# A change to a kernel

A Trainium2 kernel in raw Bass. Each change is traced through the code before it is run; then its result is given, and at the end why.

## The inputs

From the reference program:

~~~python
D_MODEL = 1024
BATCH = 1
SEQ = 128
DEPTH = 2
DEC_BATCH = 1
DEC_SEQ = 512
PAST_LEN = 128
GRID_W = 64
HEAD_DIM = 64
N_Q_HEADS = 8
N_KV_HEADS = 2
Q_PER_KV = N_Q_HEADS // N_KV_HEADS
ATTN_W = N_Q_HEADS * HEAD_DIM
KV_W = N_KV_HEADS * HEAD_DIM
WINDOW = 128
BLOCK = 128
ATTN_SCALE = 0.125
ROPE_THETA = 10000.0
NEG = -1e30
RWKV_HEADS = 4
RWKV_W = RWKV_HEADS * HEAD_DIM
DECAY_RANK = 64
ICLR_RANK = 64
GATE_RANK = 128
SHIFT_WIDTH = 3
DECAY_SCALE = 0.6065306597126334
GN_EPS = 64e-5
RWKV_IN_W = 3 * RWKV_W + GATE_RANK + 2 * DECAY_RANK + 2 * ICLR_RANK
RWKV_SPLITS = (RWKV_W, 2 * RWKV_W, 3 * RWKV_W, 3 * RWKV_W + GATE_RANK,
               3 * RWKV_W + GATE_RANK + 2 * DECAY_RANK)
FNET_GROUPS = 4
FNET_W = FNET_GROUPS * HEAD_DIM
MIX_W = ATTN_W + RWKV_W + FNET_W
IN_W = ATTN_W + 2 * KV_W + RWKV_IN_W + FNET_W
IN_SPLITS = (ATTN_W, ATTN_W + KV_W, ATTN_W + 2 * KV_W, ATTN_W + 2 * KV_W + RWKV_IN_W)
D_FF = -(-8 * D_MODEL // (3 * 256)) * 256
RMS_EPS = 1e-6
~~~

The reference program's inputs, by name, type and shape:

~~~text
x_prompt: float32 [1, 128, 1024]
x_sample: float32 [1, 512, 1024]
cache_k: float32 [1, 2, 128, 2, 64]
cache_v: float32 [1, 2, 128, 2, 64]
state_rwkv: float32 [1, 2, 2, 4, 64, 64]
c: float32 [1, 1024]
c_ctx: float32 [1024]
w_ada: float32 [2, 1024, 6144]
b_ada: float32 [2, 6144]
norm_mix_g: float32 [2, 1024]
norm_ffn_g: float32 [2, 1024]
w_in: float32 [2, 1024, 2176]
w_out: float32 [2, 1024, 1024]
attn_sink: float32 [2, 8]
rwkv_shift_w: float32 [2, 3, 1152]
rwkv_w0: float32 [2, 2, 256]
rwkv_w_up: float32 [2, 2, 64, 256]
rwkv_a0: float32 [2, 2, 256]
rwkv_a_up: float32 [2, 2, 64, 256]
rwkv_g_up: float32 [2, 128, 256]
rwkv_k_k: float32 [2, 256]
rwkv_k_a: float32 [2, 256]
rwkv_r_k: float32 [2, 4, 64]
rwkv_ln_g: float32 [2, 256]
rwkv_ln_b: float32 [2, 256]
ffn_w_in: float32 [2, 1024, 5632]
ffn_w_out: float32 [2, 2816, 1024]
norm_final_g: float32 [1024]
~~~

## The kernel

This version passes the check below. Parts that the changes do not touch are left out, as marked.

~~~python
import math
import numpy as np
import concourse.bass as bass
from concourse import mybir
from contextlib import ExitStack
D = 1024
NC_ = 128
NL = 512
T = NL + NC_
DEPTH = 2
KT = D // 128
DFF = 2816
FT = DFF // 128
HD = 64
IN_W = 2176
CH = 64
NCH = T // CH
LCH = NL // CH
DECAY = 0.6065306597126334
GN_EPS = 64e-5
# ... lines 21 to 48 stand in the diff
        tot[i % SLOTS] += 16 * DMAS[kind]
        out.append(tot[i % SLOTS])
    return out, tot
# ... lines 52 to 61 stand in the diff
    o += [("q", 0), ("q", 1), ("swap", 0), ("q", 2), ("swap", 1), ("q", 3), ("swap", 2),
          ("k", 0), ("swap", 3), ("v", 0), ("swap", 4), ("fn", 0), ("kvT", 0), ("fn", 1)]
    def prep(t):
# ... lines 65 to 70 left out
    o += prep(0) + [("ft1", i) for i in range(5)] + [("ft2", 0), ("ft2", 1)] + attn(ATT_A)
# ... lines 72 to 80 left out
ITEMS = item_order()
ITEM_AT = {x: i for i, x in enumerate(ITEMS)}
NITEM = len(ITEMS)
# ... lines 84 to 106 left out
        for hf in ((0, 1) if d == 0 else (1, 0)):
# ... lines 108 to 134 left out
class Signal:
    def __init__(self, sem, per_layer, primed=0):
        self.sem, self.per, self.made, self.primed = sem, per_layer, 0, primed
# ... lines 138 to 140 left out
    def upto(self, l, n):
        assert n + self.primed > 0
        return l * self.per + n + self.primed
# ... lines 144 to 149 left out
        self.eng, self.sem, self.per, self.n, self.l, self.most = eng, sem, per_layer, 0, 0, 0
# ... lines 151 to 156 left out
def build(nc, I, O):
# ... lines 158 to 163 left out
    with ctx:
# ... lines 165 to 167 left out
        def sig(name, per, primed=0):
            s = Signal(ctx.enter_context(nc.semaphore(name)), per, primed)
            signals[name] = s
            return s
        def sem(name):
            return ctx.enter_context(nc.semaphore(name))
        x = sb("x", [128, KT, T])
        h = sb("h", [128, KT, T])
        ring = sb("ring", [128, SLOTS, SLOT_W])
# ... lines 177 to 179 left out
        masks = sb("masks", [128, 2, 256])
        lvl = sb("lvl", [128, 2, 6, 128])
        attmask = sb("attmask", [128, 512])
        mats = sb("mats", [128, 5, 128])
        reset = sb("reset", [128, T])
        lora = sb("lora", [128, 3, 256])
        prow = sb("prow", [NPR, 128])
        par = sb("par", [128, NPR])
        cvec = sb("cvec", [128, 24])
        csil = sb("csil", [128, KT, 2])
        csil_s = sb("csil_s", [128, 16])
        mod = sb("mod", [128, 48, 2])
        gain = sb("gain", [128, 3, KT, 2])
        sink = sb("sink", [128, 8])
# ... lines 194 to 203 left out
        kcT = sb("kcT", [128, 128])
        ckv = sb("ckv", [128, 2, 128])
        kvout = sb("kvout", [128, 128])
        ident, swapm, onesD, ones64, mean64 = (mats[:, i, :] for i in range(5))
# ... lines 208 to 213 left out
        kt = mixv(8320, T)
        vtok = mixv(8960, T)
        uf = rows(9600, 2)
        S2 = rows(10880, 2)
        CC = rows(12160, 2)
# ... lines 219 to 223 left out
        hid = rows(0, FT)
        PB = 16006
# ... lines 226 to 236 left out
        rope = mix[:, PB:PB + 1024].rearrange("p (a t) -> p a t", a=2)
        Z = mix[:, PB:PB + 2560].rearrange("p (a t) -> p a t", a=5)
# ... lines 239 to 243 left out
        xin = mix[:, 0:5 * D].rearrange("p (a t) -> p a t", a=5)
        crow = mix[0:24, 5 * D:5 * D + 128]
        yout = mix[:, 0:2 * D].rearrange("p (a t) -> p a t", a=2)
# ... lines 247 to 257 stand in the diff
        h_scaled = sig("h_scaled", 2 * KT)
        h_ready = sig("h_ready", 2 * KT)
        gain_ready = sig("gain_ready", 2)
        ada_done = sig("ada_done", 24)
        par_ready = sig("par_ready", 1, primed=1)
# ... lines 263 to 266 left out
        rot_done = sig("rot_done", 5, primed=1)
# ... lines 268 to 305 left out
        xT_ps, xT_sb, c_ready = sem("xT_ps"), sem("xT_sb"), sem("c_ready")
# ... lines 307 to 314 left out
        def taken(e, l, name, settled=None):
            i = ITEM_AT[name]
            e.wait_ge(acc_free[i % 2].sem, acc_free[i % 2].upto(l, i // 2 + 1))
            if settled:
                settled()
        def layer_before(e, l, settled=None):
            for f in acc_free:
                e.wait_ge(f.sem, f.upto(l, 0))
            if settled:
                settled()
        PLAN = state_plan()
        block = ctx.enter_context(nc.Block())
        @block.sync
# ... lines 328 to 348 stand in the diff
                for j in range(3):
                    prm(PR_SHIFT + 9 * j, 9, I["rwkv_shift_w"][l, j])
# ... lines 351 to 353 left out
                prm(PR_KK, 2, I["rwkv_k_k"][l])
                prm(PR_KA, 2, I["rwkv_k_a"][l])
# ... lines 356 to 378 stand in the diff
                    def src(w, c0, n_):
                        return w[l, :, c0:c0 + n_].rearrange("(k p) c -> p k c", p=128)
                    if kind == "ada":
                        e.dma_start(dst, src(I["w_ada"], 256 * i, 256)).then_inc(done(16), 16)
                    elif kind == "rw":
                        w_ = 256 if i < 4 else 128
                        e.dma_start(dst[:, :, 0:w_], src(I["w_in"], 768 + 256 * i, w_)).then_inc(done(16), 16)
                    elif kind == "q":
                        for j in range(2):
# ... lines 388 to 403 stand in the diff
                        for g in range(2):
                            e.dma_start(dst[64 * g:64 * g + 64, 0:4, :],
                                        wo[l, 256 * g:256 * g + 256, c0:c0 + 256].rearrange(
                                            "(k p) c -> p k c", p=64)).then_inc(done(16), 16)
                        e.dma_start(dst[:, 4:8, :], wo[l, 512:1024, c0:c0 + 256].rearrange(
                            "(k p) c -> p k c", p=128)).then_inc(done(16), 16)
                    elif kind == "f1":
                        for g in range(2):
# ... lines 412 to 419 stand in the diff
                dst = O["y_s"][0, 128 * t:128 * t + 128, :] if t < 4 else O["y_p"][0]
                e.dma_start(dst, yout[:, t % 2, :]).then_inc(y_stored[t % 2], 16)
            e.wait_ge(y_stored[0], 48)
            e.wait_ge(y_stored[1], 32)
        @block.gpsimd
        def _(e):
# ... lines 426 to 431 stand in the diff
            nc.gpsimd.memset(eps[:, 1:2], 1e-12).then_inc(mn_zero, 1)
            nc.gpsimd.memset(eps[:, 2:3], GN_EPS).then_inc(mn_zero, 1)
            e.wait_ge(mn_zero, 5)
            e.wait_ge(xT_ps, 11)
            with e.Fori(0, DEPTH) as l:
                own.l, own.n = l, 0
                layer_before(e, l, settled)
# ... lines 439 to 441 left out
                e.wait_ge(ld_rope.sem, ld_rope.upto(l, 16))
                settled()
                for r in range(5):
                    dst = qt[:, r, 0:NL] if r < 4 else kt[:, 0:NL]
                    e.wait_ge(rot_raw.sem, rot_raw.upto(l, r + 1))
                    settled()
                    nc.gpsimd.tensor_tensor(dst, raw[:, r % 2, 0:NL], rope[:, 0, :], MUL).then_inc(rot_cos(), 1)
# ... lines 449 to 451 left out
                def prep(t):
                    e.wait_ge(conv_out.sem, conv_out.upto(l, 9))
                    settled()
                    e.wait_ge(acc_ready.sem, acc_ready.upto(l, ITEM_AT[("w", t, 0)] + 1))
# ... lines 456 to 478 left out
                for t in range(2):
# ... lines 480 to 486 left out
                    settled()
                e.wait_ge(kv_stored.sem, kv_stored.upto(l, 32))
                settled()
            assert own.most == POOL_CHAIN, own.most
        @block.tensor
# ... lines 492 to 499 stand in the diff
                        e.wait_ge(xT_sb, n - 1)
                    for k in range(4):
# ... lines 502 to 508 stand in the diff
                def begin(name):
                    i, lat, cx = acc_item(name)
                    e.wait_ge(acc_free[i % 2].sem, acc_free[i % 2].upto(l, i // 2))
                    return lat, cx
                def chunk(name):
                    n = CHUNK_AT[name]
                    e.wait_ge(w_ready[n % SLOTS].sem, w_ready[n % SLOTS].upto(l, READY[n]))
                    return ring[:, n % SLOTS, :]
                def both(lat, cx, w, k, n, v):
                    mm(lat[:, :], w, v[:, 0:NL], start=(k == 0), stop=(k == n - 1))
                    return mm(cx[:, 0:NC_], w, v[:, NL:T], start=(k == 0), stop=(k == n - 1))
                def norm(which):
                    lat, cx = begin(("norm", which))
                    for k in range(KT):
                        e.wait_ge(sq_ready.sem, sq_ready.upto(l, which * KT + k + 1))
                        last = both(lat, cx, onesD, k, KT, S2[:, k % 2, :])
                        last.then_inc(sq_used() if k < KT - 1 else acc_ready(), 1)
                def ada(i):
                    w = chunk(("ada", i))[:, 0:2048].rearrange("p (k c) -> p k c", k=KT)
                    bank = ps[4] if i < 8 else ps[5]
                    for g in range(2):
                        mt = 2 * i + g
                        for k in range(KT):
                            last = mm(bank[:, 2 * mt:2 * mt + 2], w[:, k, 128 * g:128 * g + 128], csil[:, k, :],
                                      start=(k == 0), stop=(k == KT - 1))
                    last.then_inc(ada_done(), 1)
                def gemm(name, w):
                    lat, cx = begin(name)
                    which = 1 if name[0] in ("gate", "up") else 0
                    for k in range(KT):
                        if name in (("rw", 0), ("gate", 0)):
# ... lines 540 to 551 stand in the diff
                    return [w[:, k, 128 * g:128 * g + 128] for k in range(KT)]
                def swap(r):
                    lat, cx = begin(("swap", r))
                    e.wait_ge(rot_raw.sem, rot_raw.upto(l, r + 1))
                    mm(lat[:, :], swapm, raw[:, r % 2, 0:NL], start=True, stop=True).then_inc(acc_ready(), 1)
                nada = [8]
                def two_ada():
                    ada(nada[0])
                    ada(nada[0] + 1)
                    nada[0] += 2
                for m in range(9):
                    gemm(("rw", m), cols(("rw", m // 2), m % 2))
                    if m % 2 == 1 or m == 8:
                        two_ada()
                for j in range(4):
                    gemm(("q", j), cols(("q", j // 2), j % 2))
                    if j >= 1:
# ... lines 569 to 577 stand in the diff
                lat, cx = begin(("kvT", 0))
                taken(e, l, ("v", 0))
# ... lines 580 to 587 stand in the diff
                    for kind, which, src in (("w", 0, 7), ("a", 1, 8)):
                        for d in range(2):
                            lat, cx = begin((kind, t, d))
                            both(lat, cx, lora[64 * d:64 * d + 64, which, 128 * t:128 * t + 128], 0, 1,
                                 ush[64 * d:64 * d + 64, src, :]).then_inc(acc_ready(), 1)
                    lat, cx = begin(("kk", t))
                    e.wait_ge(kk_sq.sem, kk_sq.upto(l, t + 1))
                    both(lat, cx, ones64, 0, 1, e01[:, 0, :]).then_inc(acc_ready(), 1)
                    lat, cx = begin(("bonus", t))
                    e.wait_ge(rk_prod.sem, rk_prod.upto(l, t + 1))
                    both(lat, cx, ones64, 0, 1, e01[:, 1, :]).then_inc(acc_ready(), 1)
# ... lines 599 to 611 stand in the diff
                        taken(e, l, ("ft1", 3))
                        taken(e, l, ("ft1", 4))
                    for t in range(4):
                        mm(lat[:, :], Z[:, t, 256 * f:256 * f + 128], tc_[:, 512 * t:512 * t + 512],
# ... lines 616 to 623 stand in the diff
                    def scores(n):
                        b, i = seq[n]
                        j, g = i % 4, i // 4
# ... lines 627 to 629 left out
                        at = 0
                        for kind, t in key_tiles(b):
                            src = kcT[rowsl, :] if kind == "cache" else kt[rowsl, 128 * t:128 * t + 128]
                            last = mm(lat[:, at:at + 128], q, src, start=True, stop=True)
                            at += 128
                        last.then_inc(acc_ready(), 1)
# ... lines 636 to 662 left out
                    def out_transposes():
# ... lines 664 to 669 left out
                        last.then_inc(acc_ready(), 1)
# ... lines 671 to 686 left out
                def recurrence(ht, items_before, heads_before):
# ... lines 688 to 692 left out
                    for d in range(2):
                        tr(ps[7][:, 128 * d:128 * d + 128], s0in[:, d, :], ident).then_inc(s0_ps(), 1)
                    for g, group in enumerate(GROUPS):
# ... lines 696 to 730 left out
                        for lv in range(1, 6):
                            at = gb + (lv - 1) * ng
# ... lines 733 to 784 left out
                        for (p, d, t, hf, ck) in chain_steps(group):
# ... lines 786 to 800 left out
                            if needs_state(ck, d):
                                mm(ps[2 * p][:, 384:512], MN[:, p, 0, hf, :], S, start=True, stop=True).then_inc(
# ... lines 803 to 814 left out
                for t in range(2):
                    lat, cx = begin(("mean", t))
                    both(lat, cx, mean64, 0, 1, ush[:, 2 + t, :]).then_inc(acc_ready(), 1)
                for t in range(2):
                    lat, cx = begin(("var", t))
                    e.wait_ge(ysq_ready.sem, ysq_ready.upto(l, t + 1))
                    both(lat, cx, mean64, 0, 1, e01[:, t, :]).then_inc(acc_ready(), 1)
                for t in range(2):
                    lat, cx = begin(("g", t))
                    both(lat, cx, lora[:, 2, 128 * t:128 * t + 128], 0, 1, ush[:, 6, :]).then_inc(acc_ready(), 1)
# ... lines 825 to 830 left out
                for m in range(KT):
                    w = cols(("wo", m // 2), m % 2)
                    lat, cx = begin(("out", m))
                    for n, k in enumerate((0, 1, 2, 3, 6, 7, 4, 5)):
                        if m == 0 and k in (4, 5):
                            taken(e, l, ("g", k - 4))
                        last = both(lat, cx, w[k], n, KT, src_of[k])
                    last.then_inc(acc_ready(), 1)
                norm(1)
                for i in range(FT):
                    w = cols(("f1", i), 0)
# ... lines 842 to 853 stand in the diff
            for k in range(KT):
                e.wait_ge(sq_ready.sem, sq_ready.upto(DEPTH, k + 1))
                mm(lat[:, :], onesD, S2[:, k % 2, 0:NL], start=(k == 0), stop=(k == KT - 1))
                mm(cx[:, 0:NC_], onesD, S2[:, k % 2, NL:T], start=(k == 0), stop=(k == KT - 1)).then_inc(
                    sq_used.sem if k < KT - 1 else acc_ready.sem, 1)
            e.wait_ge(h_scaled.sem, h_scaled.upto(DEPTH, KT))
            for t in range(5):
                for g in range(2):
# ... lines 862 to 864 left out
                    for k in range(4):
                        last = tr(ps[4 + n % 4][:, 128 * k:128 * k + 128],
                                  h[:, 4 * g + k, 128 * t:128 * t + 128], ident)
                last.then_inc(yT_ps, 1)
        @block.scalar
# ... lines 870 to 885 stand in the diff
                        taken(e, l, ("out", k))
                    if k >= 2:
                        e.wait_ge(sq_used.sem, sq_used.upto(l, which * (KT - 1) + k - 1))
                    act(S2[:, k % 2, :], x[:, k, :], ACT.Square).then_inc(sq_ready(), 1)
            def norm_root(l, which):
                i, lat, cx = acc_item(("norm", which))
                e.wait_ge(acc_ready.sem, acc_ready.upto(l, i + 1))
# ... lines 893 to 902 left out
            with e.Fori(0, DEPTH) as l:
                def ready(name):
                    i, lat, cx = acc_item(name)
                    e.wait_ge(acc_ready.sem, acc_ready.upto(l, i + 1))
                    return acc_free[i % 2], lat, cx
                layer_before(e, l)
# ... lines 909 to 916 stand in the diff
                e.wait_ge(pads_zero.sem, pads_zero.upto(l, 1))
                for m in range(9):
                    free, lat, cx = ready(("rw", m))
                    if m >= 2:
                        e.wait_ge(conv_out.sem, conv_out.upto(l, m - 1))
                    act(raw[:, m % 2, 1:513], lat[:, :], ACT.Copy)
                    act(raw[:, m % 2, 514:642], cx[:, 0:NC_], ACT.Copy)
                    w1 = par[:, PR_SHIFT + 9 + m:PR_SHIFT + 10 + m]
                    act(ush[:, m, 0:NL], lat[:, :], ACT.Copy, scale=w1)
                    act(ush[:, m, NL:T], cx[:, 0:NC_], ACT.Copy, scale=w1).then_inc(free(), 1)
                for r, name in enumerate((("q", 0), ("q", 1), ("q", 2), ("q", 3), ("k", 0))):
                    free, lat, cx = ready(name)
                    sc = 0.125 if r < 4 else 1.0
                    dst = qt[:, r, NL:T] if r < 4 else kt[:, NL:T]
                    if r < 2:
                        e.wait_ge(conv_out.sem, conv_out.upto(l, 9))
                    else:
                        e.wait_ge(rot_cos.sem, rot_cos.upto(l, r - 1))
                        e.wait_ge(acc_ready.sem, acc_ready.upto(l, ITEM_AT[("swap", r - 2)] + 1))
                    act(raw[:, r % 2, 0:NL], lat[:, :], ACT.Copy, scale=sc).then_inc(rot_raw(), 1)
                    act(dst, cx[:, 0:NC_], ACT.Copy, scale=sc).then_inc(free(), 1)
                free, lat, cx = ready(("v", 0))
                act(KK[:, 0:NL], lat[:, :], ACT.Copy)
                act(KK[:, NL:T], cx[:, 0:NC_], ACT.Copy).then_inc(free(), 1)
                def fcopy(f):
                    free, lat, cx = ready(("fn", f))
                    act(uf[:, f, 0:NL], lat[:, :], ACT.Copy)
                    act(uf[:, f, NL:T], cx[:, 0:NC_], ACT.Copy).then_inc(free(), 1)
                fcopy(0)
# ... lines 946 to 951 stand in the diff
                act(ush[:, 7, :], ush[:, 7, :], ACT.Tanh).then_inc(lora_in(), 1)
                fcopy(1)
                def prep(t):
                    for kind, slot0 in (("w", None), ("a", 6)):
                        for d in range(2):
                            free, lat, cx = ready((kind, t, d))
                            bias = par[:, (PR_W0 if kind == "w" else PR_A0) + 2 * d + t:
                                       (PR_W0 if kind == "w" else PR_A0) + 2 * d + t + 1]
                            dst = S2[:, d, :] if kind == "w" else h[:, 6 + d, :]
                            act(dst[:, 0:NL], lat[:, :], ACT.Sigmoid, bias=bias)
                            act(dst[:, NL:T], cx[:, 0:NC_], ACT.Sigmoid, bias=bias).then_inc(free(), 1)
                    e.wait_ge(kk_raw.sem, kk_raw.upto(l, t + 1))
                    act(e01[:, 0, :], KK, ACT.Square).then_inc(kk_sq(), 1)
                    free, lat, cx = ready(("kk", t))
                    act(e01[:, 0, 0:NL], lat[:, :], ACT.Sqrt, bias=eps[:, 1:2])
                    act(e01[:, 0, NL:T], cx[:, 0:NC_], ACT.Sqrt, bias=eps[:, 1:2]).then_inc(free(), 1)
                    free, lat, cx = ready(("bonus", t))
                    act(e01[:, 1, 0:NL], lat[:, :], ACT.Copy)
                    act(e01[:, 1, NL:T], cx[:, 0:NC_], ACT.Copy).then_inc(free(), 1)
# ... lines 971 to 977 left out
                for t in range(5):
                    free, lat, cx = ready(("ft1", t))
                    act(Z[:, t, :], lat[:, :], ACT.Copy).then_inc(free(), 1)
                for f in range(2):
                    free, lat, cx = ready(("ft2", f))
                    act(uf[:, f, 0:NL], lat[:, :], ACT.Copy)
                    act(uf[:, f, NL:T], cx[:, 0:128], ACT.Copy).then_inc(free(), 1)
                def attention(blocks, done):
# ... lines 986 to 993 left out
                    def ptcopy(n):
# ... lines 995 to 999 left out
                        act(PT[:, m % 2, 0:w], ps[4 + m % 2][:, 0:w], ACT.Copy).then_inc(pt_sb(), 1)
                    for bi, b in enumerate(blocks):
# ... lines 1002 to 1009 left out
                        free, lat, cx = ready(("oT", b))
                        act(qt[:, :, 128 * b:128 * b + 128], lat[:, :].rearrange("p (j t) -> p j t", j=4),
                            ACT.Copy).then_inc(free(), 1)
                attention(ATT_A, 0)
                def recurrence(ht):
# ... lines 1015 to 1019 left out
                    for g, group in enumerate(GROUPS):
# ... lines 1021 to 1023 left out
                        for n, (p, d, t) in enumerate(group):
                            e.wait_ge(tok_ps.sem, tok_ps.upto(l, base + n + 1))
                            act(W1A[p][:, :, 64:128], ps[2 * p][:, 0:128].rearrange("p (a t) -> p a t", a=2), ACT.Copy)
                            act(TOK[p], ps[2 * p][:, 128:512].rearrange("p (a t) -> p a t", a=3),
                                ACT.Copy).then_inc(tok_sb(), 1)
                        for lv in range(5):
                            for n, (p, d, t) in enumerate(group):
                                e.wait_ge(xt_ps.sem, xt_ps.upto(l, gb + lv * ng + n + 1))
                                act(Xi[p], ps[2 * p + 1][:, 256:512].rearrange("p (a t) -> p a t", a=2),
                                    ACT.Copy).then_inc(xt_sb(), 1)
                        for n, (p, d, t) in enumerate(group):
                            e.wait_ge(w1_ps.sem, w1_ps.upto(l, base + n + 1))
                            act(W1A[p][:, :, 0:64], ps[2 * p][:, 0:128].rearrange("p (a t) -> p a t", a=2),
                                ACT.Copy).then_inc(w1_sb(), 1)
                        for n, (p, d, t) in enumerate(group):
                            e.wait_ge(ug_ps.sem, ug_ps.upto(l, base + n + 1))
                            act(UG[p], ps[2 * p + 1][:, 256:512].rearrange("p (a t) -> p a t", a=2),
                                ACT.Copy).then_inc(ug_sb(), 1)
# ... lines 1042 to 1044 left out
                    act(stout, ps[6][:, 0:256].rearrange("p (a t) -> p a t", a=2), ACT.Copy).then_inc(fin_sb(), 1)
# ... lines 1046 to 1052 left out
                for t in range(2):
                    free, lat, cx = ready(("var", t))
                    act(e01[:, t, 0:NL], lat[:, :], ACT.Sqrt, bias=eps[:, 2:3])
                    act(e01[:, t, NL:T], cx[:, 0:NC_], ACT.Sqrt, bias=eps[:, 2:3]).then_inc(free(), 1)
# ... lines 1057 to 1061 left out
                for i in range(FT):
                    i_, lat, cx = acc_item(("gate", i))
                    e.wait_ge(acc_ready.sem, acc_ready.upto(l, i_ + 1))
                    act(hid[:, i, 0:NL], lat[:, :], ACT.Sigmoid)
                    act(hid[:, i, NL:T], cx[:, 0:NC_], ACT.Sigmoid).then_inc(hid_sig(), 1)
# ... lines 1067 to 1071 left out
            e.wait_ge(acc_ready.sem, acc_ready.upto(DEPTH, 1))
            act(rot[:, 0:NL], ps[0][:, :], ACT.Sqrt, bias=eps[:, 0:1])
            act(rot[:, NL:T], ps[2][:, 0:NC_], ACT.Sqrt, bias=eps[:, 0:1]).then_inc(acc_free[0].sem, 1)
            for t in range(5):
# ... lines 1076 to 1078 left out
                for g in range(2):
                    n = 2 * t + g
                    last = act(yout[:, t % 2, 512 * g:512 * g + 512], ps[4 + n % 4][:, :], ACT.Copy)
                last.then_inc(yT_sb, 1)
        @block.vector
        def _(e):
            own = Own(e, dve_own, DVE_CHAIN)
# ... lines 1086 to 1095 stand in the diff
                                       ADD, MUL).then_inc(gain_ready(), 1)
                e.wait_ge(gain_ready.sem, gain_ready.upto(l, which + 1))
            def norm_scale(l, which, n, per_stream):
                taken(e, l, ("norm", which))
                own.after(V.reciprocal(rot, rot))
                for k in range(KT):
                    for s, (a, b) in enumerate(STREAMS):
# ... lines 1103 to 1106 left out
            with e.Fori(0, DEPTH) as l:
                own.l, own.n = l, 0
                def ready(name):
                    i, lat, cx = acc_item(name)
                    e.wait_ge(acc_ready.sem, acc_ready.upto(l, i + 1))
                    return acc_free[i % 2], lat, cx
                e.wait_ge(par_ready.sem, par_ready.upto(l, 1))
                e.wait_ge(ada_done.sem, ada_done.upto(l, 8))
# ... lines 1115 to 1128 left out
                e.wait_ge(ld_rope.sem, ld_rope.upto(l, 16))
                for r in range(5):
                    free, lat, cx = ready(("swap", r))
                    dst = qt[:, r, 0:NL] if r < 4 else kt[:, 0:NL]
                    e.wait_ge(rot_done.sem, rot_done.upto(l, r))
                    V.tensor_tensor(rot[:, 0:NL], lat[:, :], rope[:, 1, :], MUL).then_inc(free(), 1)
                    taken(e, l, ("swap", r))
                    e.wait_ge(rot_cos.sem, rot_cos.upto(l, r + 1))
                    V.tensor_tensor(dst, dst, rot[:, 0:NL], ADD).then_inc(rot_done(), 1)
                e.wait_ge(ada_done.sem, ada_done.upto(l, 24))
# ... lines 1139 to 1143 left out
                def prep(t):
# ... lines 1145 to 1149 left out
                    c0 = CC[:, 0, :].rearrange("p (c t) -> p c t", t=CH)
# ... lines 1151 to 1184 left out
                def attention(blocks, done):
                    seq = [(b, i) for b in blocks for i in range(8)]
                    def softmax_in(n):
# ... lines 1188 to 1190 left out
                        c0, c1 = mask_cols(b)
                        free, lat, cx = ready(("s", b, i))
# ... lines 1193 to 1217 left out
                def recurrence(ht):
                    for g, group in enumerate(GROUPS):
# ... lines 1220 to 1236 left out
                        for lv in range(1, 6):
                            at = gb + (lv - 1) * ng
# ... lines 1239 to 1293 left out
                for t in range(2):
                    free, lat, cx = ready(("mean", t))
# ... lines 1296 to 1298 left out
                for t in range(2):
# ... lines 1300 to 1306 left out
                    free, lat, cx = ready(("g", t))
                    V.tensor_tensor(y[:, 0:NL], y[:, 0:NL], lat[:, :], MUL)
                    V.tensor_tensor(y[:, NL:T], y[:, NL:T], cx[:, 0:NC_], MUL).then_inc(free(), 1)
                def residual(name, m, gate_at):
                    free, lat, cx = ready((name, m))
# ... lines 1312 to 1317 left out
                for i in range(FT):
# ... lines 1319 to 1323 left out
                    free, lat, cx = ready(("up", i))
# ... lines 1325 to 1381 left out
        for f, fn in (("c", np.cos(a)), ("s", -np.sin(a))):
# ... lines 1383 to 1393 left out
def kernel(**inputs):
# ... lines 1395 to 1398 left out
    arrays, I, O = {}, {}, {}
# ... lines 1400 to 1402 left out
        I[name] = nc.dram_tensor("in_" + name, a.shape, f32, kind="ExternalInput").ap()
    for name, shape in OUTS:
        O[name] = nc.dram_tensor("out_" + name, shape, f32, kind="ExternalOutput").ap()
# ... lines 1406 to 1408 left out
~~~

## The check

Each version is built for the chip and then run in the instruction-level simulator with its race detector on. The run must end, and the outputs must be finite and agree with the reference within bounds. A version can fail by a data race, a semaphore race, a deadlock, NaN or inf, wrong values, a read of memory that it has not written, or a refusal by the build. The simulator fills memory that was never written with NaN and refuses most reads of bytes that still belong to an earlier tile.

## Change 1, to the kernel above

~~~diff
--- before.py
+++ after.py
@@ -21,28 +21,29 @@
 RMS_EPS = 1e-6
 STREAMS = ((0, NL), (NL, T))
 LEVELS = (1, 2, 4, 8, 16, 32)
-SLOTS = 3
-SLOT_W = FT * 128
+SLOTS = 4
+SLOT_W = 2048
+FH = FT // 2
 PR_ADA, PR_NMIX, PR_NFFN, PR_SHIFT, PR_W0, PR_A0, PR_KK, PR_KA, PR_RK, PR_LNG, PR_LNB = (
     0, 48, 56, 64, 91, 95, 99, 101, 103, 105, 107)
 NPR = 109
 def chunk_order():
     order = [("ada", i) for i in range(8)]
-    proj = [("rw", i) for i in range(5)] + [("q", 0), ("q", 1), ("kv", 0), ("fn", 0)]
+    proj = [("rw", i) for i in range(5)] + [("q", 0), ("q", 1), ("k", 0), ("v", 0), ("fn", 0), ("fn", 1)]
     ada = 8
-    for n, p in enumerate(proj):
+    for p in proj:
         order.append(p)
-        if n < 8:
+        if p[0] in ("rw", "q", "v"):
             order += [("ada", ada), ("ada", ada + 1)]
             ada += 2
-    order += [("dftc", 0), ("dfts", 0)]
-    order += [("wo", i) for i in range(4)] + [("f1", i) for i in range(FT)] + [("f2", i) for i in range(KT)]
+    order += [("dftx", 0), ("dftc", 0), ("dfts", 0)]
+    order += [("wo", i) for i in range(4)] + [("f1", i) for i in range(FT)] + [("f2", i) for i in range(2 * KT)]
     return order
 CHUNKS = chunk_order()
 CHUNK_AT = {c: i for i, c in enumerate(CHUNKS)}
 NCHUNK = len(CHUNKS)
 assert NCHUNK % SLOTS == 0
-DMAS = {"ada": 1, "rw": 1, "q": 4, "kv": 1, "fn": 1, "dftc": 3, "dfts": 2, "wo": 3, "f1": 2, "f2": 1}
+DMAS = {"ada": 1, "rw": 1, "q": 4, "k": 1, "v": 1, "fn": 1, "dftx": 3, "dftc": 1, "dfts": 1, "wo": 3, "f1": 2, "f2": 1}
 def ready_counts():
     tot, out = [0] * SLOTS, []
     for i, (kind, _) in enumerate(CHUNKS):
@@ -52,10 +53,11 @@
 READY, READY_TOT = ready_counts()
 LAST_ITEM = {("q", i): ("q", 2 * i + 1) for i in range(2)}
 LAST_ITEM.update({("rw", i): ("rw", min(2 * i + 1, 8)) for i in range(5)})
-LAST_ITEM.update({("kv", 0): ("v", 0), ("fn", 0): ("fn", 1), ("dftc", 0): ("ft2", 1), ("dfts", 0): ("ft2", 1)})
+LAST_ITEM.update({("k", 0): ("k", 0), ("v", 0): ("v", 0), ("fn", 0): ("fn", 0), ("fn", 1): ("fn", 1)})
+LAST_ITEM.update({(t, 0): ("ft2", 1) for t in ("dftx", "dftc", "dfts")})
 LAST_ITEM.update({("wo", i): ("out", 2 * i + 1) for i in range(4)})
 LAST_ITEM.update({("f1", i): ("up", i) for i in range(FT)})
-LAST_ITEM.update({("f2", i): ("f2", i) for i in range(KT)})
+LAST_ITEM.update({("f2", i): ("f2", i // 2) for i in range(2 * KT)})
 def item_order():
     o = [("norm", 0), ("small", 0)]
     o += [("rw", m) for m in range(9)]
@@ -247,11 +249,14 @@
         PS = ctx.enter_context(nc.psum_tensor("PS", [128, 8, 512], f32))
         ps = [PS[:, i, :] for i in range(8)]
         ld_const = sem("ld_const")
-        ld_par = sig("ld_par", 16 * 21)
+        ld_x = [sem(f"ld_x{t}") for t in range(5)]
+        ld_tab = sem("ld_tab")
+        ld_prow = sig("ld_prow", 16 * 15)
+        ld_par = sig("ld_par", 16 * 6)
         ld_rope = sig("ld_rope", 16)
         ld_state = [sig(f"ld_state{t}", 64) for t in range(2)]
         w_ready = [sig(f"w_ready{s}", READY_TOT[s]) for s in range(SLOTS)]
-        acc_ready = sig("acc_ready", NITEM)
+        acc_ready = sig("acc_ready", NITEM, primed=2)
         acc_free = [sig(f"acc_free{i}", NITEM // 2, primed=1) for i in range(2)]
         sq_ready = sig("sq_ready", 2 * KT)
         sq_used = sig("sq_used", 2 * (KT - 1))
@@ -328,21 +333,18 @@
         def _(e):
             def settled():
                 e.sem_inc(sp_passed)
-            e.dma_start(xin[:, 0:4, :], I["x_sample"][0].rearrange("(a p) d -> p a d", p=128)).then_inc(ld_const, 16)
-            e.dma_start(xin[:, 4, :], I["x_prompt"][0]).then_inc(ld_const, 16)
             e.dma_start(crow[0:8, :], I["c"][0].rearrange("(a p) -> a p", p=128)).then_inc(ld_const, 16)
             e.dma_start(crow[8:16, :], I["c_ctx"].rearrange("(a p) -> a p", p=128)).then_inc(ld_const, 16)
             e.dma_start(crow[16:24, :], I["norm_final_g"].rearrange("(a p) -> a p", p=128)).then_inc(ld_const, 16)
             e.dma_start(mats[:, :, :], I["t_mats"]).then_inc(ld_const, 16)
-            e.dma_start(masks[:, :, :], I["t_masks"]).then_inc(ld_const, 16)
-            e.dma_start(lvl[:, :, :, :], I["t_lvl"]).then_inc(ld_const, 16)
-            e.dma_start(attmask[:, :], I["t_attmask"]).then_inc(ld_const, 16)
-            e.dma_start(reset[:, :], I["t_reset"]).then_inc(ld_const, 16)
+            for t in range(5):
+                src_x = I["x_sample"][0, 128 * t:128 * t + 128, :] if t < 4 else I["x_prompt"][0]
+                e.dma_start(xin[:, t, :], src_x).then_inc(ld_x[t], 16)
             with e.Fori(0, DEPTH) as l:
                 e.wait_ge(par_ready.sem, par_ready.upto(l, 0))
                 settled()
                 def prm(at, n, src):
-                    e.dma_start(prow[at:at + n, :], src.rearrange("(a p) -> a p", p=128)).then_inc(ld_par(16), 16)
+                    e.dma_start(prow[at:at + n, :], src.rearrange("(a p) -> a p", p=128)).then_inc(ld_prow(16), 16)
                 prm(PR_ADA, 48, I["b_ada"][l])
                 prm(PR_NMIX, 8, I["norm_mix_g"][l])
                 prm(PR_NFFN, 8, I["norm_ffn_g"][l])
@@ -356,23 +358,23 @@
                 prm(PR_RK, 2, I["rwkv_r_k"][l].rearrange("h d -> (h d)"))
                 prm(PR_LNG, 2, I["rwkv_ln_g"][l])
                 prm(PR_LNB, 2, I["rwkv_ln_b"][l])
-                layer_before(e, l, settled)
-                e.dma_start(lora[:, 0, :], I["rwkv_w_up"][l].rearrange("d r c -> (d r) c")).then_inc(ld_par(16), 16)
-                e.dma_start(lora[:, 1, :], I["rwkv_a_up"][l].rearrange("d r c -> (d r) c")).then_inc(ld_par(16), 16)
-                e.dma_start(lora[:, 2, :], I["rwkv_g_up"][l]).then_inc(ld_par(16), 16)
-                e.dma_start(ckv[:, 0, :], I["cache_k"][0, l].rearrange("s h d -> s (h d)")).then_inc(ld_par(16), 16)
-                e.dma_start(ckv[:, 1, :], I["cache_v"][0, l].rearrange("s h d -> s (h d)")).then_inc(ld_par(16), 16)
-                e.dma_start(sink[:, :], I["attn_sink"][l].partition_broadcast(128)).then_inc(ld_par(16), 16)
-                e.dma_start(rope, I["t_rope"]).then_inc(ld_rope(16), 16)
                 for n, (kind, i) in enumerate(CHUNKS):
-                    if n >= SLOTS:
-                        old = CHUNKS[n - SLOTS]
-                        if old[0] == "ada":
-                            e.wait_ge(ada_done.sem, ada_done.upto(l, old[1] + 1))
-                            settled()
-                        else:
-                            e.wait_ge(acc_ready.sem, acc_ready.upto(l, ITEM_AT[LAST_ITEM[old]] + 1))
-                            settled()
+                    if n == 8:
+                        layer_before(e, l, settled)
+                        e.dma_start(lora[:, 0, :], I["rwkv_w_up"][l].rearrange("d r c -> (d r) c")).then_inc(ld_par(16), 16)
+                        e.dma_start(lora[:, 1, :], I["rwkv_a_up"][l].rearrange("d r c -> (d r) c")).then_inc(ld_par(16), 16)
+                        e.dma_start(lora[:, 2, :], I["rwkv_g_up"][l]).then_inc(ld_par(16), 16)
+                        e.dma_start(ckv[:, 0, :], I["cache_k"][0, l].rearrange("s h d -> s (h d)")).then_inc(ld_par(16), 16)
+                        e.dma_start(ckv[:, 1, :], I["cache_v"][0, l].rearrange("s h d -> s (h d)")).then_inc(ld_par(16), 16)
+                        e.dma_start(sink[:, :], I["attn_sink"][l].partition_broadcast(128)).then_inc(ld_par(16), 16)
+                        e.dma_start(rope, I["t_rope"]).then_inc(ld_rope(16), 16)
+                    old = CHUNKS[n - SLOTS]
+                    if old[0] == "ada":
+                        e.wait_ge(ada_done.sem, ada_done.upto(l, old[1] + 1))
+                    else:
+                        e.wait_ge(acc_ready.sem,
+                                  acc_ready.upto(l, ITEM_AT[LAST_ITEM[old]] + 1 - (NITEM if n < SLOTS else 0)))
+                    settled()
                     sl = n % SLOTS
                     dst = ring[:, sl, 0:2048].rearrange("p (k c) -> p k c", k=KT)
                     done = w_ready[sl]
@@ -388,16 +390,16 @@
                             for g in range(2):
                                 e.dma_start(dst[:, :, 128 * j + 64 * g:128 * j + 64 * g + 64],
                                             src(I["w_in"], 128 * i + 64 * j + 256 * g, 64)).then_inc(done(16), 16)
-                    elif kind == "kv":
-                        e.dma_start(dst, src(I["w_in"], 512, 256)).then_inc(done(16), 16)
-                    elif kind == "fn":
-                        e.dma_start(dst, src(I["w_in"], 1920, 256)).then_inc(done(16), 16)
+                    elif kind in ("k", "v", "fn"):
+                        c0 = {"k": 512, "v": 640, "fn": 1920 + 128 * i}[kind]
+                        e.dma_start(dst[:, :, 0:128], src(I["w_in"], c0, 128)).then_inc(done(16), 16)
+                    elif kind == "dftx":
+                        e.dma_start(ring[:, sl, 0:128], I["t_dftcx"]).then_inc(done(16), 16)
+                        e.dma_start(ring[:, sl, 128:256], I["t_dftsx"]).then_inc(done(16), 16)
+                        e.dma_start(ring[:, sl, 256:512], I["t_chan"]).then_inc(done(16), 16)
                     elif kind in ("dftc", "dfts"):
                         e.dma_start(ring[:, sl, 0:2048].rearrange("p (k c) -> p k c", k=4),
                                     I["t_" + kind]).then_inc(done(16), 16)
-                        e.dma_start(ring[:, sl, 2048:2176], I["t_" + kind + "x"]).then_inc(done(16), 16)
-                        if kind == "dftc":
-                            e.dma_start(ring[:, sl, 2176:2432], I["t_chan"]).then_inc(done(16), 16)
                     elif kind == "wo":
                         wo = I["w_out"]
                         c0 = 256 * i
@@ -412,8 +414,10 @@
                             e.dma_start(dst[:, :, 128 * g:128 * g + 128],
                                         src(I["ffn_w_in"], DFF * g + 128 * i, 128)).then_inc(done(16), 16)
                     else:
-                        e.dma_start(ring[:, sl, :].rearrange("p (k c) -> p k c", k=FT),
-                                    I["ffn_w_out"][l, :, 128 * i:128 * i + 128].rearrange(
+                        m, hf = i // 2, i % 2
+                        e.dma_start(ring[:, sl, 0:FH * 128].rearrange("p (k c) -> p k c", k=FH),
+                                    I["ffn_w_out"][l, FH * 128 * hf:FH * 128 * (hf + 1),
+                                                   128 * m:128 * m + 128].rearrange(
                                         "(k p) c -> p k c", p=128)).then_inc(done(16), 16)
             for t in range(5):
                 e.wait_ge(yT_sb, t + 1)
@@ -426,6 +430,10 @@
             own = Own(e, pool_own, POOL_CHAIN)
             def settled():
                 e.sem_inc(pool_passed)
+            e.dma_start(masks[:, :, :], I["t_masks"]).then_inc(ld_tab, 16)
+            e.dma_start(lvl[:, :, :, :], I["t_lvl"]).then_inc(ld_tab, 16)
+            e.dma_start(attmask[:, :], I["t_attmask"]).then_inc(ld_tab, 16)
+            e.dma_start(reset[:, :], I["t_reset"]).then_inc(ld_tab, 16)
             nc.gpsimd.memset(MN[:, :, :, :, :], 0.0).then_inc(mn_zero, 1)
             nc.gpsimd.memset(s0in[:, :, :], 0.0).then_inc(mn_zero, 1)
             nc.gpsimd.memset(eps[:, 0:1], RMS_EPS).then_inc(mn_zero, 1)
@@ -492,8 +500,10 @@
         def _(e):
             mm = nc.tensor.matmul
             tr = nc.tensor.transpose
-            e.wait_ge(ld_const, 16 * 10)
+            e.wait_ge(ld_const, 16 * 4)
+            tr(ps[6][:, 0:24], crow, ident[0:24, 0:24]).then_inc(xT_ps, 1)
             for t in range(5):
+                e.wait_ge(ld_x[t], 16)
                 for g in range(2):
                     n = 2 * t + g
                     if n >= 2:
@@ -502,7 +512,6 @@
                         last = tr(ps[4 + n % 2][:, 128 * k:128 * k + 128],
                                   xin[:, t, 512 * g + 128 * k:512 * g + 128 * k + 128], ident)
                     last.then_inc(xT_ps, 1)
-            tr(ps[6][:, 0:24], crow, ident[0:24, 0:24]).then_inc(xT_ps, 1)
             e.wait_ge(c_ready, 3)
             e.wait_ge(xT_sb, 10)
             with e.Fori(0, DEPTH) as l:
@@ -540,12 +549,13 @@
                             e.wait_ge(h_ready.sem, h_ready.upto(l, which * KT + k + 1))
                         last = both(lat, cx, w[k], k, KT, h[:, k, :])
                     last.then_inc(acc_ready(), 1)
+                for i in range(4):
+                    ada(i)
                 norm(0)
-                e.wait_ge(ld_par.sem, ld_par.upto(l, ld_par.per))
+                e.wait_ge(ld_prow.sem, ld_prow.upto(l, ld_prow.per))
                 lat, cx = begin(("small", 0))
-                tr(lat[:, 0:NPR], prow[:, :], ident[0:NPR, 0:NPR])
-                tr(lat[:, 128:256], ckv[:, 0, :], ident).then_inc(acc_ready(), 1)
-                for i in range(8):
+                tr(lat[:, 0:NPR], prow[:, :], ident[0:NPR, 0:NPR]).then_inc(acc_ready(), 1)
+                for i in range(4, 8):
                     ada(i)
                 def cols(name, g):
                     w = chunk(name)[:, 0:2048].rearrange("p (k c) -> p k c", k=KT)
@@ -569,9 +579,9 @@
                         swap(j - 1)
                     if j % 2 == 1:
                         two_ada()
-                gemm(("k", 0), cols(("kv", 0), 0))
+                gemm(("k", 0), cols(("k", 0), 0))
                 swap(3)
-                gemm(("v", 0), cols(("kv", 0), 1))
+                gemm(("v", 0), cols(("v", 0), 0))
                 swap(4)
                 two_ada()
                 gemm(("fn", 0), cols(("fn", 0), 0))
@@ -580,8 +590,10 @@
                 for t in range(4):
                     tr(lat[:, 128 * t:128 * t + 128], KK[:, 128 * t:128 * t + 128], ident)
                 tr(cx[:, 0:128], KK[:, NL:T], ident)
-                tr(cx[:, 128:256], kt[:, NL:T], ident).then_inc(acc_ready(), 1)
-                gemm(("fn", 1), cols(("fn", 0), 1))
+                tr(cx[:, 128:256], kt[:, NL:T], ident)
+                e.wait_ge(ld_par.sem, ld_par.upto(l, ld_par.per))
+                tr(cx[:, 256:384], ckv[:, 0, :], ident).then_inc(acc_ready(), 1)
+                gemm(("fn", 1), cols(("fn", 1), 0))
                 def prep(t):
                     if t == 0:
                         e.wait_ge(lora_in.sem, lora_in.upto(l, 1))
@@ -599,13 +611,14 @@
                 prep(0)
                 taken(e, l, ("fn", 0))
                 taken(e, l, ("fn", 1))
-                tc_, ts_ = chunk(("dftc", 0)), chunk(("dfts", 0))
+                tx_ = chunk(("dftx", 0))
                 for t in range(5):
                     lat, cx = begin(("ft1", t))
                     for f in range(2):
-                        last = mm(lat[:, 256 * f:256 * f + 256], uf[:, f, 128 * t:128 * t + 128], tc_[:, 2176:2432],
+                        last = mm(lat[:, 256 * f:256 * f + 256], uf[:, f, 128 * t:128 * t + 128], tx_[:, 256:512],
                                   start=True, stop=True)
                     last.then_inc(acc_ready(), 1)
+                tc_, ts_ = chunk(("dftc", 0)), chunk(("dfts", 0))
                 for f in range(2):
                     lat, cx = begin(("ft2", f))
                     if f == 0:
@@ -616,8 +629,8 @@
                            start=(t == 0), stop=False)
                         mm(lat[:, :], Z[:, t, 256 * f + 128:256 * f + 256], ts_[:, 512 * t:512 * t + 512],
                            start=False, stop=(t == 3))
-                    mm(cx[:, 0:128], Z[:, 4, 256 * f:256 * f + 128], tc_[:, 2048:2176], start=True, stop=False)
-                    mm(cx[:, 0:128], Z[:, 4, 256 * f + 128:256 * f + 256], ts_[:, 2048:2176],
+                    mm(cx[:, 0:128], Z[:, 4, 256 * f:256 * f + 128], tx_[:, 0:128], start=True, stop=False)
+                    mm(cx[:, 0:128], Z[:, 4, 256 * f + 128:256 * f + 256], tx_[:, 128:256],
                        start=False, stop=True).then_inc(acc_ready(), 1)
                 def attention(blocks, done):
                     seq = [(b, i) for b in blocks for i in range(8)]
@@ -842,12 +855,13 @@
                     gemm(("gate", i), w)
                     gemm(("up", i), cols(("f1", i), 1))
                 for m in range(KT):
-                    w = chunk(("f2", m)).rearrange("p (k c) -> p k c", k=FT)
                     lat, cx = begin(("f2", m))
                     for k in range(FT):
+                        if k % FH == 0:
+                            w = chunk(("f2", 2 * m + k // FH))[:, 0:FH * 128].rearrange("p (k c) -> p k c", k=FH)
                         if m == 0:
                             taken(e, l, ("up", k))
-                        last = both(lat, cx, w[:, k, :], k, FT, hid[:, k, :])
+                        last = both(lat, cx, w[:, k % FH, :], k, FT, hid[:, k, :])
                     last.then_inc(acc_ready(), 1)
             lat, cx = ps[0], ps[2]
             layer_before(e, DEPTH)
@@ -870,16 +884,16 @@
         def _(e):
             act = nc.scalar.activation
             e.wait_ge(mn_zero, 5)
+            e.wait_ge(xT_ps, 1)
+            act(cvec[:, :], ps[6][:, 0:24], ACT.Copy).then_inc(c_ready, 1)
+            e.wait_ge(c_ready, 1)
+            act(csil_s[:, :], cvec[:, 0:16], ACT.Sigmoid).then_inc(c_ready, 1)
             for n in range(10):
                 t, g = n // 2, n % 2
-                e.wait_ge(xT_ps, n + 1)
+                e.wait_ge(xT_ps, n + 2)
                 c = slice(128 * t, 128 * t + 128)
                 act(x[:, 4 * g:4 * g + 4, c], ps[4 + n % 2][:, :].rearrange("p (k t) -> p k t", k=4),
                     ACT.Copy).then_inc(xT_sb, 1)
-            e.wait_ge(xT_ps, 11)
-            act(cvec[:, :], ps[6][:, 0:24], ACT.Copy).then_inc(c_ready, 1)
-            e.wait_ge(c_ready, 1)
-            act(csil_s[:, :], cvec[:, 0:16], ACT.Sigmoid).then_inc(c_ready, 1)
             def norm_square(l, which):
                 for k in range(KT):
                     if which == 1:
@@ -909,8 +923,7 @@
                 norm_square(l, 0)
                 norm_root(l, 0)
                 free, lat, cx = ready(("small", 0))
-                act(par[:, :], lat[:, 0:NPR], ACT.Copy)
-                act(kcT[:, :], lat[:, 128:256], ACT.Copy).then_inc(free(), 1)
+                act(par[:, :], lat[:, 0:NPR], ACT.Copy).then_inc(free(), 1)
                 taken(e, l, ("small", 0))
                 act(omka[:, :], par[:, PR_KA:PR_KA + 2], ACT.Copy, scale=-1.0, bias=1.0).then_inc(par_ready(), 1)
                 norm_shift(l, 0)
@@ -946,6 +959,7 @@
                 free, lat, cx = ready(("kvT", 0))
                 act(vtok[:, 0:NL], lat[:, :], ACT.Copy)
                 act(vtok[:, NL:T], cx[:, 0:128], ACT.Copy)
+                act(kcT[:, :], cx[:, 256:384], ACT.Copy)
                 act(kvout[:, :], cx[:, 128:256], ACT.Copy).then_inc(free(), 1)
                 e.wait_ge(conv_out.sem, conv_out.upto(l, 9))
                 act(ush[:, 6, :], ush[:, 6, :], ACT.Sigmoid)
@@ -1086,10 +1100,11 @@
             V = nc.vector
             for s in signals.values():
                 if s.primed:
-                    e.sem_inc(s.sem)
+                    e.sem_inc(s.sem, s.primed)
             e.wait_ge(c_ready, 2)
             V.tensor_tensor(csil[:, :, :].rearrange("p k s -> p s k"), cvec[:, 0:16].rearrange("p (s k) -> p s k", s=2),
                             csil_s.rearrange("p (s k) -> p s k", s=2), MUL).then_inc(c_ready, 1)
+            e.wait_ge(ld_tab, 64)
             def gains(l, which):
                 g = par[:, (PR_NMIX, PR_NFFN)[which]:(PR_NMIX, PR_NFFN)[which] + 8].unsqueeze(2).to_broadcast([128, 8, 2])
                 V.scalar_tensor_tensor(gain[:, which, :, :], mod[:, 24 * which + 8:24 * which + 16, :], 1.0, g,
~~~

### Trace

1. The hunks in order.
   - Constants: `SLOTS` 3→4, `SLOT_W` 2816→2048, `FH`=11, and a new chunk order with new `DMAS` and `LAST_ITEM`.
   - Semaphores: `ld_x[0..4]`, `ld_tab`, `ld_prow` (240) and `ld_par` (96) are new or resized, and `acc_ready` gets `primed=2`.
   - SP: x goes in five DMAs and the tables leave this queue. `prm` counts on `ld_prow`, `layer_before` moves to n == 8, and every chunk waits on `CHUNKS[n - SLOTS]`.
   - SP loads: k, v, fn, dftx, dftc, dfts and half f2 chunks.
   - Pool: four table DMAs count on `ld_tab`.
   - Tensor: the crow transpose goes first, `ada(0..3)` goes before `norm(0)`, the cache-K transpose moves from small to kvT `cx[:, 256:384]`, dftx is split off, and f2 reads halves.
   - Scalar: c comes first, `xT_ps` thresholds are n+2, and `kcT` is copied at kvT.
   - Vector: it primes by `s.primed` and waits for `ld_tab`.

2. Chunk arithmetic. ada starts with 8, then pairs follow 5 rw, 2 q and 1 v, giving 24. The total is 24 + 11 + 3 + 4 + 22 + 16 = 80, and 80 % 4 = 0. Positions are rw0 8, rw4 20, q0 23, q1 26, k 29, v 30, ada22/23 31/32, fn0 33, fn1 34, dftx 35, dftc 36, dfts 37, wo 38–41, f1 42–63, f2 64–79. The tensor stream runs two_ada after rw m=1,3,5,7,8, q j=1,3 and after swap(4), and then fn0. The orders match.

3. DMA counts per kind. q is 2×2=4, dftx has three `dma_start` lines, dftc and dfts have one, k/v/fn have one, wo three, f1 two, f2 one. All equal `DMAS`, so `READY` is exact. Each chunk wait asks for the full total of its slot, and the next load into that slot waits for the consumer, so two chunks never share a pending count.

4. Sizes. An f2 half is 11·128 = 1408 ≤ 2048, dftc is 2048, and dftx ends at 512. The ring goes from 8448 to 8192 words per partition, so space shrinks.

5. Negative indices at n < 4. n=0 gives `CHUNKS[-4]` = ("f2",12), whose last item is ("f2",6). With ("f2",7) the last item, the offset is (NITEM−2)+1−NITEM = −1, so `upto(0,-1)` = 1 and the assert sees 1 > 0. n=1 is the same. n=2,3 give offset 0 and value 2. Layer 1 asks NITEM+1 and NITEM+2, which are exactly f2 6 and f2 7 of layer 0. Slot 0 held f2,12, so the released slot is the right one.

6. Can the prime race with Tensor's increments of `acc_ready`? The vector loop walks `signals` in creation order, so `acc_ready` is raised before `acc_free0`. Tensor's first `acc_ready` increment follows `begin(("norm", 0))`, which waits `acc_free[0]` ≥ 1. `ada(0..3)` before it raises only `ada_done`. All visible waiters use `upto`, so +2 shifts them together, the final `upto(DEPTH, 1)` included.

7. Does the new SP order block? Chunks 4..7 wait for ada 0..3, which now run before `norm(0)`. Chunk 8 waits for ada 4. Between stand norm, `ld_prow` and small. The prow DMAs are issued before the chunk loop, and norm needs x, scalar and `acc_free[0]`, which Vector raises. `ld_par` is awaited by Tensor at kvT, while its DMAs go out at n == 8 behind `layer_before`, which asks only for the previous layer. No cycle forms.

8. `ld_prow` count. Visible calls are ada, two norms, three shifts, KK, KA, RK, LNG, LNB: 11. Lines 351 to 353 are left out; the old total of 21 with six non-prm loads leaves 15, which is 240. `ld_par` is 6·16 = 96.

9. Early ada in layer 1 writes `ps[4]` before a layer wait. Are layer 0's readers of bank 4 finished? Its mod, attention and recurrence reads precede the FFN on scalar and vector. Tensor has begun the f2 items behind `acc_free` and passed `taken(e, l, ("up", k))`. Vector frees up items after those reads, and scalar's `hid_sig` stands after its own. Layer 0's `ps[4]` use by x transposes is closed by `e.wait_ge(xT_sb, 10)`.

10. Startup. `ld_const` gets crow ×3 and mats = 64 = `16 * 4`. crow makes `xT_ps` 1, and group n makes n+2, matching scalar. Tensor at n ≥ 2 waits `xT_sb` n−1, which is the copy of n−2 in the same bank. `c_ready` goes 1, 2, 3, with Tensor waiting for 3. Pool's wait for 11 still means all transposes. The crow bank 6 is separate from 4 and 5.

11. Tables. masks, lvl, attmask and reset count 64 on `ld_tab`, issued before any Pool wait. The Trainium skill's DMA section says only the full count means landed, and `e.wait_ge(ld_tab, 64)` is full. Pool and Tensor users, if any, are in omitted lines; prep on Pool follows `conv_out` from Vector, and so inherits the wait.

12. Moved cache data. `tr(cx[:, 256:384], ckv[:, 0, :], ident)` follows the `ld_par` wait and fits the 512-column bank. Scalar copies to `kcT` before the kvT `free()`. Scores come many items later and later begins of that parity require the free. `lora` is first read in prep and `ckv[:, 1]` in attention, both after the wait. `sink` readers are not printed; one before kvT would lack a wait, but its place in softmax comes later.

13. `rope` lands in `mix` after `layer_before`, and both users wait on `ld_rope`. Chunks 0..7 before that write only the ring. `par` reads wait through `ld_prow` and `par_ready`, and prow rewriting waits for the previous `par_ready`.

14. f2 release. Position 65 (f2,1) waits for up 19. Position 67 (f2,3) waits for up 21, which is issued before any f2. Position 68 waits for f2 item 0, which needs only chunks 64 and 65. dftx in slot 3 is held until ("ft2",1), covering the `tx_[:, 0:128]` and `tx_[:, 128:256]` reads. wo1 at 39 waits on it and is first needed much later.

15. Weighing. The riskiest new access is the early ada write to bank 4 in layer 1, closed by `taken(e, l, ("up", k))`. Next is the first-slot wait, closed by `primed=2` and the prime loop order. Left over are the unseen readers of `sink` and the two-argument `sem_inc`. No printed line shows a fault, so a pass is forecast.

Verdict before the run: it passes the check (chance of passing: 84 in 100).

### Result

The version passed the check.

## Why change 1 passed

A near version deadlocked:

~~~text
DeadlockException: Deadlock detected!
simulate(): machine quiescent with 41 timeline(s) still parked — deadlock:
  core 0 I-1064: parked on SemWait { wait: SyncWait { sync_type: semaphore, id: 109, ant_name: Some("ld_rope"), wait_mode: sem_ge_reg, wait_value: None, wait_reg: Some("Pool_tmp_1061") }, receive_overhead_ns: 8 }
  core 0 I-11384: parked on SemWait { wait: SyncWait { sync_type: semaphore, id: 125, ant_name: Some("par_ready"), wait_mode: sem_ge_reg, wait_value: None, wait_reg: Some("DVE_tmp_8355") }, receive_overhead_ns: 11 }
[cut]
~~~

From that version to this one:

~~~diff
--- before.py
+++ after.py
@@ -1101,5 +1101,5 @@
             for s in signals.values():
                 if s.primed:
-                    e.sem_inc(s.sem)
+                    e.sem_inc(s.sem, s.primed)
             e.wait_ge(c_ready, 2)
             V.tensor_tensor(csil[:, :, :].rearrange("p k s -> p s k"), cvec[:, 0:16].rearrange("p (s k) -> p s k", s=2),
~~~

The place most likely to break was the start of the chunk loop. `acc_ready` has `primed=2`, so `upto` adds 2 to every wait, and the semaphore must really start at 2. In layer 0 SP waits for 1 before chunks 0 and 1, and for 2 before chunks 2 and 3. Tensor's first increment of `acc_ready` comes in `norm(0)`, after `ada(0)` to `ada(3)`, which need those very chunks. `e.sem_inc(s.sem, s.primed)` supplies the 2 with no help from Tensor.

The near version used `e.sem_inc(s.sem)`, which by this reading adds 1. SP passes chunks 0 and 1 and stops at chunk 2. Tensor stops in `ada(2)` on its weights, so neither moves. SP never reaches `n == 8`, where the `ld_rope` load is issued, so Pool parks on `ld_rope`. Scalar never gets a finished norm and never raises `par_ready` past its prime, so Vector parks on `par_ready`. The message names these two downstream waits. The SP and Tensor pair is likely, since the printed part does not name it.

The rule comes from the code: the increments made at start must equal the constant that `upto` adds.

On a chip. No chip run of this version is shown, and a pass in the simulator leaves that open.

The trace in hindsight. The forecast was right. Steps 5 and 6 decided it: step 5 derived the waits of 1 and 2 for the first four chunks, and step 6 tied the +2 to the prime loop. Step 7 adds that `ada(0..3)` run before `norm(0)`, but did not join this to the wait of 2; the cycle of the near version follows from the two together.



Step 5 took ("f2",7) as the last item from left-out lines, step 8 inferred four unseen `prm` calls, step 9 leaned on unseen bank readers, and steps 11 and 12 on unseen table and `sink` readers. The pass settles for the simulator the two-argument `sem_inc` and the `sink` doubt.

To carry over. When a semaphore's wait offset is raised above 1, check that the start-up increment adds the same amount, and that waits met by the prime alone come before any instruction whose own inputs depend on them.
